# A change to a kernel

A Trainium2 kernel in Tile for eight cores. Each change is traced through the code before it is run; then its result is given, and at the end why.

## The inputs

From the reference program:

~~~python
D_MODEL = 1024
BATCH = 1
SEQ = 256
DEPTH = 2
HEAD_DIM = 64
MLA_HEADS = 6
MLA_NOPE = 64
MLA_ROPE = 32
MLA_V = 64
MLA_Q_LORA = 256
MLA_KV_LORA = 128
NSA_HEADS = 6
NSA_KV_HEADS = 2
NSA_GROUP = NSA_HEADS // NSA_KV_HEADS
NSA_BRANCHES = 3
CMP_LEN = 32
CMP_STRIDE = 16
CMP_HIDDEN = 128
SEL_LEN = 64
SEL_TOPK = 16
WINDOW = 512
SB_HEADS = 4
D_MIX = MLA_HEADS * MLA_V + NSA_HEADS * HEAD_DIM + SB_HEADS * HEAD_DIM
D_FF = 2816
ROPE_THETA = 500000.0
PARTIAL_ROT = HEAD_DIM // 4
Q_BLOCK = 128
EPS = 1e-6
NEG_INF = -1e30
FORCE_SCORE = 1e4
NSA_KV_W = NSA_KV_HEADS * HEAD_DIM
IN_WIDTHS = (MLA_Q_LORA, MLA_KV_LORA, MLA_ROPE,
             NSA_HEADS * HEAD_DIM,
             NSA_KV_W, NSA_KV_W, NSA_KV_W, NSA_KV_W, NSA_KV_W, NSA_KV_W,
             NSA_HEADS * NSA_BRANCHES,
             SB_HEADS * HEAD_DIM, SB_HEADS * HEAD_DIM, SB_HEADS * HEAD_DIM)
D_IN = sum(IN_WIDTHS)
kernel_name = 'hybrid_mla_nsa_stickbreak_macaron'
~~~

The reference program's inputs, by name, type and shape, before any split over the cores:

~~~text
x: bfloat16 [1, 256, 1024]
ffn1_norm: bfloat16 [2, 1024]
ffn1_w_gate: bfloat16 [2, 1024, 2816]
ffn1_w_up: bfloat16 [2, 1024, 2816]
ffn1_w_down: bfloat16 [2, 2816, 1024]
mix_norm: bfloat16 [2, 1024]
w_in: bfloat16 [2, 1024, 2354]
mla_q_norm: bfloat16 [2, 256]
mla_w_uq: bfloat16 [2, 256, 576]
mla_kv_norm: bfloat16 [2, 128]
mla_w_ukv: bfloat16 [2, 128, 768]
nsa_gate_bias: bfloat16 [2, 18]
nsa_cmp_pos_k: bfloat16 [2, 32, 64]
nsa_cmp_w1_k: bfloat16 [2, 2048, 128]
nsa_cmp_w2_k: bfloat16 [2, 128, 64]
nsa_cmp_pos_v: bfloat16 [2, 32, 64]
nsa_cmp_w1_v: bfloat16 [2, 2048, 128]
nsa_cmp_w2_v: bfloat16 [2, 128, 64]
w_out: bfloat16 [2, 1024, 1024]
ffn2_norm: bfloat16 [2, 1024]
ffn2_w_gate: bfloat16 [2, 1024, 2816]
ffn2_w_up: bfloat16 [2, 1024, 2816]
ffn2_w_down: bfloat16 [2, 2816, 1024]
final_norm: bfloat16 [1024]
~~~

## The kernel

This version passes the check below. Parts that the changes do not touch are left out, as marked.

~~~python
import numpy as np
import concourse.bass as bass
from concourse import mybir
BF = mybir.dt.bfloat16
F16 = mybir.dt.float16
F32 = mybir.dt.float32
I32 = mybir.dt.int32
A = mybir.AluOpType
AF = mybir.ActivationFunctionType
MESH = ("core_a", "core_b", "hbm")
GROUPS = [list(range(8))]
BIG = 1e30
EPS = 1e-6
# ... lines 14 to 27 left out
def _tables():
# ... lines 29 to 32 left out
    def rope_tab(tok, rot):
        half = rot // 2
# ... lines 35 to 50 left out
        put(c, "id", np.tile(np.eye(32), (4, 1)))
# ... lines 52 to 59 left out
def kernel(tc, ins, outs):
    nc = tc.nc
    PE, ACT, DVE, POOL, SP = nc.tensor, nc.scalar, nc.vector, nc.gpsimd, nc.sync
# ... lines 63 to 72 left out
        tc.tile_pool(name="ps", bufs=7, space=bass.MemoryType.PSUM) as pp,
        tc.tile_pool(name="psd", bufs=1, space=bass.MemoryType.PSUM) as pd_pool,
        tc.manual_schedule(),
    ):
        def psum(dt=F32, n=512):
            return pp.tile([128, n], dt, name="ps", tag="ps")
        def after(dma, ins_):
            if ins_ is not None:
                tc.add_manual_dep(dma.ins, ins_.ins.name,
                                  mybir.DependencyInfo(mybir.DependencyClass.Sync, mybir.DependencyReason.DATA), reason="pace loads")
            return dma
        W = {}
        def load_gu(key, l, n, hold=None):
            w = W.setdefault(key, {})
            for a, b in (("g", "gate"), ("u", "up")):
                w[a] = wf.tile([128, 8, 352], BF, name="w" + a)
                after(SP.dma_start(out=w[a][:], in_=ins[n + "_w_" + b][l].rearrange("(k p) f -> p k f", p=128)), hold)
        def load_d(key, l, n, hold=None):
            w = W.setdefault(key, {})
            w["d"] = wf.tile([128, 3, 1024], BF, name="wd")
            after(SP.dma_start(out=w["d"][:, 0:2, :], in_=ins[n + "_w_down"][l][0:256, :].rearrange("(m p) f -> p m f", p=128)), hold)
            after(SP.dma_start(out=w["d"][:96, 2, :], in_=ins[n + "_w_down"][l][256:352, :]), hold)
        IN = {"A": (0, 416), "B": (800, 1568), "C": (1842, 2354), "D": (416, 800), "E": (1568, 1842)}
        def load_in(l, parts, hold=None):
            w = W.setdefault(("mix", l), {})
            wi = ins["w_in"][l].rearrange("(k p) f -> p k f", p=128)
            for n in parts:
                a, b = IN[n]
                w[n] = wm.tile([128, 8, b - a], BF, name="wi" + n)
                after(SP.dma_start(out=w[n][:], in_=wi[:, :, a:b]), hold)
        def load_lat(l, hold=None):
            w = W.setdefault(("mix", l), {})
            w["ukv"] = wm.tile([128, 768], BF, name="wukv")
            after(SP.dma_start(out=w["ukv"][:], in_=ins["mla_w_ukv"][l]), hold)
            w["uq"] = wm.tile([128, 2, 576], BF, name="wuq")
            after(SP.dma_start(out=w["uq"][:], in_=ins["mla_w_uq"][l].rearrange("(k p) f -> p k f", p=128)), hold)
        def load_cmp(l, hold=None):
            w = W.setdefault(("mix", l), {})
            w["w1"], w["w2"] = {}, {}
            for t in "kv":
                w["w1"][t] = wm.tile([128, 8, 256], BF, name="w1" + t)
                after(SP.dma_start(out=w["w1"][t][:], in_=ins["nsa_cmp_w1_" + t][l].rearrange("(q p b) f -> p q (b f)", p=128, b=2)), hold)
                w["w2"][t] = wm.tile([128, 64], BF, name="w2" + t)
                after(SP.dma_start(out=w["w2"][t][:], in_=ins["nsa_cmp_w2_" + t][l]), hold)
        def load_out(l, hold=None):
            w = W.setdefault(("mix", l), {})
# ... lines 119 to 128 stand in the diff
        ACT.dma_start(out=c16[:], in_=c16_d[:, :])
        ident, sel = c16[:, 0:128], c16[:, 128:160]
        rows1 = cp.tile([16, 128], BF, name="rows1")
# ... lines 132 to 138 stand in the diff
        for i, n in ((1, "mix_norm"), (2, "ffn2_norm")):
            ACT.dma_start(out=rows[16 * i:16 * i + 16, :], in_=ins[n][:, :].rearrange("l (k p) -> (l k) p", p=128))
# ... lines 141 to 148 stand in the diff
            pid = SP.partition_id()
            SP.dma_start(out=tab[:], in_=tab_d[bass.ds(pid, 1), :, :].rearrange("o p f -> p (o f)"))
        def T(name, rows_=slice(0, 128)):
            a, b = TC[name]
            return tab[rows_, a:b]
        eps = cp.tile([128, 1], F32, name="eps")
        DVE.memset(eps[:], EPS)
        scr = cp.tile([128, 1], F32, name="scr")
        def table(func):
            ACT.activation(scr[:], eps[:], func)
        table(AF.Sqrt)
        ones = {}
        for n in (1024,):
            ones[n] = cp.tile([128, 128], BF, name="ones%d" % n)
            DVE.memset(ones[n][:], 1.0 / n)
        ident_b = cp.tile([128, 128], BF, name="ident_b")
        DVE.tensor_copy(out=ident_b[:], in_=ident)
        xT = cp.tile([128, 8, 32], F32, name="xT")
        ps = psum(BF, 1024)
        for k in range(8):
            PE.transpose(ps[:, 32 * k:32 * k + 32], xin[:, 128 * k:128 * k + 128], ident_b[:32, :32])
        DVE.tensor_copy(out=xT[:].rearrange("p k t -> p (k t)"), in_=ps[:, 0:256])
        colsf = cp.tile([128, 64], F32, name="colsf")
        pcol = cp.tile([128, 2, 32], BF, name="pcol")
        mask = cp.tile([128, 256], F32, name="mask")
        half = cp.tile([128, 256], F32, name="half")
        cmask = cp.tile([128, 16], F32, name="cmask")
        def early_consts():
            ps1 = psum(BF, 1024)
            PE.transpose(ps1[:, 0:16], rows1[:], ident_b[:16, :16])
            DVE.tensor_copy(out=colsf[:, 0:16], in_=ps1[:, 0:16])
        def late_consts():
            ps = psum(BF, 1024)
            PE.transpose(ps[:, 0:64], rows[:], ident_b[:64, :64])
            for b in range(2):
                PE.transpose(ps[:, 64 + 32 * b:96 + 32 * b], prow[:, b::2], ident_b[:32, :32])
# ... lines 185 to 190 left out
            ci = tp.tile([128, 16], F32, name="cs")
# ... lines 192 to 199 left out
        onef = cp.tile([128, 256], F32, name="onef")
        POOL.memset(onef[:], 1.0)
        qnsa = cp.tile([128, 192], F16, name="qnsa")
        POOL.memset(qnsa[:], 0.0)
        qsb = cp.tile([128, 2, 64], F16, name="qsb")
        POOL.memset(qsb[:], 0.0)
        p1 = cp.tile([128, 96], F16, name="p1")
        POOL.memset(p1[:], 0.0)
        ss = cp.tile([128, 1], F32, name="ss")
        POOL.memset(ss[:], 1.0)
        g5 = cp.tile([128, 4, 5], F32, name="g5")
        POOL.memset(g5[:], 0.0)
        xx = cp.tile([128, 2, 2, 4, 6], F16, name="xx")
        nhalf = cp.tile([128, 1], F32, name="nhalf")
        POOL.memset(nhalf[:], -0.5)
        suf = cp.tile([128, 257], F32, name="suf")
        POOL.memset(suf[:, 256:257], 1.0)
        def norm(col, out, mid=None, dummies=2):
# ... lines 218 to 222 left out
            ps = psum()
# ... lines 224 to 238 left out
        def ffn(cc, sems, bufs, col, w, prep=None, mid=None, on_ag=None, on_rs=None):
# ... lines 240 to 244 left out
            for h, s in enumerate((sa0, sa1)):
                inc = cc.remote_dma_broadcast_einops(ev[h][:], hn[:, 4 * h:4 * h + 4, :].rearrange("p k t -> p (k t)"), remote_sem=s, repeat="R p f -> S p R f")
            if on_ag:
                on_ag(hlast)
            for h, s in enumerate((sa0, sa1)):
                cc.wait_inc(s, inc, acquire=[ev[h][:]])
# ... lines 251 to 281 left out
            def down(dt, ms):
                if dt not in pd:
                    pd[dt] = psum()
# ... lines 285 to 287 left out
            def send(dt):
                src = pd[dt][:, 0:256].rearrange("p (r t) -> p r t", r=8)
                dst = snd[dt // 4][:, :, dt % 4, :]
                return ACT.copy(out=dst, in_=src) if dt % 2 else DVE.tensor_copy(out=dst, in_=src)
# ... lines 292 to 300 left out
            for h, s in enumerate((sr0, sr1)):
                inc = cc.remote_dma_broadcast_einops(rc[h][:], snd[h][:].rearrange("p r k t -> p r (k t)"), remote_sem=s, rearrange="R p S f -> S p R f")
            if on_rs:
                on_rs(last)
            warm(3)
            for h, s in enumerate((sr0, sr1)):
                cc.wait_inc(s, inc, acquire=[rc[h][:]])
            arr = None
            for h in range(2):
                if h:
                    warm(1)
                ps = psum()
                for s in range(8):
                    i = PE.matmul(ps[:, 0:128], ident, rc[h][:, s, :], start=s == 0, stop=s == 7)
                    arr = arr or i
# ... lines 316 to 329 stand in the diff
            if dup > 1:
                a, b = (v.unsqueeze(2).to_broadcast([n, nh, dup, w_]) for v in (a, b))
            return DVE.tensor_tensor(out=out, in0=a, in1=b, op=A.add)
        def natural(a):
            return a.rearrange("p (j r i) -> p r j i", j=2, r=8)
        def split(a):
            return a.rearrange("p (r j i) -> p r j i", j=2, r=8)
        def mix(cc, sems, bufs, l, w, late, on_k, on_v, on_h):
            s_k, s_l, s_v, s_h = sems
            evk, evl, evv, evh = bufs
            hn = tp.tile([128, 8, 32], F16, name="hn")
            norm(16 + 8 * l, hn, dummies=6)
            table(AF.Exp)
            wA, wB, wC, wD, wE = (w[n] for n in "ABCDE")
            st = [slice(32 * e, 32 * e + 32) for e in range(4)]
            cols_ = lambda wt, o, n: (lambda k: wt[:, k, o:o + n])
            def strips(srcs, ks=range(8)):
                for k in ks:
                    for e, (ps, rhs, n) in enumerate(srcs):
                        PE.matmul(ps[st[e], 0:n], hn[:, k, :], rhs(k), start=k == 0, stop=k == 7, tile_position=(0, 32 * e))
            def turn(ps_out, x, e, col=0):
                PE.matmul(ps_out, x, ident[st[e], st[e]], start=True, stop=True, tile_position=(32 * e, col))
            pk = psum()
            strips([(pk, cols_(wB, o, 128), 128) for o in (256, 512, 0, 128)])
            h2 = lambda a: a.rearrange("p (g d) -> p g d", g=2)[:, :, 0:16]
            kt = tp.tile([128, 128], F16, name="kt")
            s96 = slice(0, 96)
            rope(h2(kt[s96, :]), h2(pk[s96, 0:128]), s96, T("ck", s96), T("sk", s96), 2, 8, mid=lambda: ACT.copy(out=kt[:], in_=pk[:, 0:128]))
            for q in range(2):
                POOL.tensor_copy(out=xx[:, q, :, :, 0:2], in_=pcol[:, :, 16 * q + 8 * l:16 * q + 8 * l + 8].rearrange("p b (h m) -> p b m h", h=2))
            psb = psum()
            strips([(psb, cols_(wC, 0, 128), 128), (psb, cols_(wC, 128, 128), 128), (psb, cols_(wE, 18, 128), 128), (psb, cols_(wE, 146, 128), 128)])
            ktb = tp.tile([128, 128], F16, name="ktb")
            ACT.copy(out=ktb[:], in_=psb[:, 0:128])
            pn, pgs = psum(), psum()
            strips([(pn, (lambda k, h=h: wD[:, k, :].rearrange("p (g h d) -> p h g d", g=2, h=3)[:, h]), 128) for h in range(3)] + [(pgs, cols_(wE, 0, 18), 18)])
            ptk = psum()
            PE.matmul(ptk[:, 0:64], kt[0:64, :], ident[0:64, 0:64], start=True, stop=True)
            PE.matmul(ptk[:, 64:192], ktb[:], ident, start=True, stop=True)
            kk = tp.tile([128, 128], F16, name="kk")
            ksent = ACT.copy(out=kk[:], in_=ptk[:, 0:128])
            inc_k = cc.remote_dma_broadcast_einops(evk[:], kk[:], remote_sem=s_k, repeat="R p f -> S p R f")
            on_k(ksent)
            nq = tp.tile([96, 128], F16, name="nq")
            rope(h2(nq[:]), h2(pn[s96, 0:128]), s96, T("cq", s96), T("sq", s96), 2, 8, mid=lambda: ACT.activation(nq[:], pn[0:96, 0:128], AF.Copy, scale=-0.125))
            pxs = [psum(), psum()]
            for q in range(2):
                pv4 = pxs[q][:, 0:32].rearrange("p (b m c) -> p b m c", b=2, m=4)
                for c in range(4):
                    g, b = c // 2, c % 2
                    for e in range(4):
                        PE.matmul(pv4[st[e], b, :, 2 * g:2 * g + 2], kt[st[2 + q], 64 * g + b:64 * g + b + 63:2], sel[st[2 + q], 8 * e:8 * e + 8],
                                  start=True, stop=True, tile_position=(64 + 32 * q, 32 * e))
            for q in range(2):
# ... lines 384 to 407 stand in the diff
                for q, t in enumerate("kv"):
                    for hf in range(2):
                        for j in range(8):
                            m, b = j // 2, j % 2
                            PE.matmul(ph[:, 12 * q + 6 * hf:12 * q + 6 * hf + 6], w["w1"][t][:, 4 * hf + m, 128 * b:128 * b + 128], xx[:, q, b, m, :], start=j == 0, stop=j == 7)
                hs = tp.tile([128, 16], F32, name="hs")
                phc = tp.tile([128, 24], F32, name="phc")
                DVE.tensor_copy(out=phc[:], in_=ph[:, 0:24])
                pos = phc[:].rearrange("p (k x) -> p k x", k=2)[:, :, 0:8:7].unsqueeze(3).to_broadcast([128, 2, 2, 4])
# ... lines 417 to 434 stand in the diff
                DVE.tensor_tensor_reduce(out=s[:n], in0=src, in1=mask[:n], scale=1.0, scalar=3e38, op0=A.add, op1=A.min, accum_out=mn[:n])
                sm = tp.tile([128, 1], F32, name="sm_sm", bufs=6)
                p = ap.tile([128, 256], F16, name=name)
                ACT.activation(natural(p[:n]), split(s[:n]), AF.Exp, bias=mn[:n], scale=-1.0, accum_out=sm[:n])
                def fin():
                    DVE.reciprocal(out=sm[:n], in_=sm[:n])
# ... lines 441 to 503 stand in the diff
                ACT.copy(out=qT[:], in_=ptn[:, 0:192])
                pab = psum()
                for i in range(3):
# ... lines 507 to 537 stand in the diff
                PE.matmul(ps[:n, 0:256], qab[:, o:o + n], evl[:, :, 0:32], start=True, stop=False)
                PE.matmul(ps[:n, 0:256], qab[:, o:o + n], evl[:, :, 32:64], start=False, stop=False)
# ... lines 540 to 628 stand in the diff
                        h = 2 * i + e
# ... lines 630 to 653 stand in the diff
            for h in range(6):
                PE.transpose(ps[0:64, 128 * h:128 * h + 128], w["ukv"][:, 128 * h:128 * h + 64], ident_b[:])
            w["ukT"] = wm.tile([64, 6, 128], BF, name="ukT")
            ACT.copy(out=w["ukT"][:].rearrange("p i f -> p (i f)"), in_=ps[0:64, 0:768])
        def seq(*fs):
            def run(trigger):
                for f, *a in fs:
                    f(*a, hold=trigger)
            return run
        tabs = lambda hold: load_tab()
        plan = {
            (0, "ag1"): seq((load_d, ("f1", 0), 0, "ffn1"), (tabs,), (load_in, 0, "BC")),
# ... lines 666 to 681 left out
        evl = cm.tile([128, 8, 96], F16, name="evl")
        evv = cm.tile([128, 8, 128], F16, name="evv")
        evh = cm.tile([128, 8, 16], F32, name="evh")
        fall = [cm.tile([32, 8, 512], BF, name="fall%d" % h) for h in range(2)]
        mixb = [evk, evl, evv, evh]
        bufs = evA + rcA + mixb + fall
        with tc.collective(replica_groups=GROUPS, shared_outs=[b[:] for b in bufs], sems=26) as cc:
            for l in range(2):
                s = cc.sems[12 * l:12 * l + 12]
# ... lines 691 to 698 left out
            for h in range(2):
                ps = psum(BF, 1024)
# ... lines 701 to 704 left out
                inc = cc.remote_dma_broadcast_einops(fall[h][:], fo[:], remote_sem=cc.sems[24 + h], repeat="R p f -> S p R f")
            for h in range(2):
                cc.wait_inc(cc.sems[24 + h], inc, acquire=[fall[h][:]])
                SP.dma_start(out=outs[0][0].rearrange("(r p) d -> p r d", p=32)[:, :, 512 * h:512 * h + 512], in_=fall[h][:])
~~~

## The check

Each version is built for the chip and then run in the instruction-level simulator with its race detector on. The run must end, and the outputs must be finite and agree with the reference within bounds. A version can fail by a data race, a semaphore race, a deadlock, NaN or inf, wrong values, a read of memory that it has not written, or a refusal by the build. The simulator fills memory that was never written with NaN and refuses most reads of bytes that still belong to an earlier tile. Tile gives a tile its slot at its first write; tiles of one tag take their slots in the order in which the code first writes them, while other ready work may be reordered; a deadlock over slots is found when the kernel is built.

## Change 1, to the kernel above

~~~diff
--- before.py
+++ after.py
@@ -119,10 +119,10 @@
             w["o"] = wm.tile([128, 8, 1024], BF, name="wo", tag="wo")
             wo = ins["w_out"][l]
             after(SP.dma_start(out=w["o"][:, 6:8, :], in_=wo[768:1024, :].rearrange("(i p) f -> p i f", p=128)), hold)
-            after(SP.dma_start(out=w["o"][:, 3:6, :], in_=wo[0:384, :].rearrange("(i p) f -> p i f", p=128)), hold)
             for g in range(2):
                 after(SP.dma_start(out=w["o"][64 * g:64 * g + 64, 0:3, :],
                                    in_=wo[384 + 192 * g:576 + 192 * g, :].rearrange("(h d) f -> d h f", d=64)), hold)
+            after(SP.dma_start(out=w["o"][:, 3:6, :], in_=wo[0:384, :].rearrange("(i p) f -> p i f", p=128)), hold)
         xin = ap.tile([32, 1024], BF, name="xin", tag="xio")
         SP.dma_start(out=xin[:], in_=ins["x"][0])
         c16 = cp.tile([128, 160], F16, name="c16")
@@ -132,7 +132,6 @@
         SP.dma_start(out=rows1[:], in_=ins["ffn1_norm"][:, :].rearrange("l (k p) -> (l k) p", p=128))
         rows = cp.tile([64, 128], BF, name="rows")
         prow = cp.tile([32, 256], BF, name="prow")
-        brow = cp.tile([128, 2, 256], BF, name="brow")
         gbias = cp.tile([128, 2, 18], BF, name="gbias")
         DVE.memset(rows[:], 0.0)
         load_gu(("f1", 0), 0, "ffn1")
@@ -141,8 +140,8 @@
         ACT.dma_start(out=rows[48:56, :], in_=ins["final_norm"][:].rearrange("(k p) -> k p", p=128))
         for q, t in enumerate("kv"):
             SP.dma_start(out=prow[16 * q:16 * q + 16, :], in_=ins["nsa_cmp_pos_" + t][:, :, :].rearrange("l (q s) d -> (l q) (s d)", s=4))
-        SP.dma_start(out=brow[64:96, :, 0:128], in_=ins["mla_kv_norm"][:, :].unsqueeze(0).to_broadcast([32, 2, 128]))
-        SP.dma_start(out=brow[96:128, :, :], in_=ins["mla_q_norm"][:, :].unsqueeze(0).to_broadcast([32, 2, 256]))
+        SP.dma_start(out=rows[56:60, :], in_=ins["mla_q_norm"][:, :].rearrange("l (k p) -> (l k) p", p=128))
+        SP.dma_start(out=rows[60:62, :], in_=ins["mla_kv_norm"][:, :])
         SP.dma_start(out=gbias[96:128, :, :], in_=ins["nsa_gate_bias"][:, :].unsqueeze(0).to_broadcast([32, 2, 18]))
         tab = cp.tile([128, TW], F32, name="tab")
         def load_tab():
@@ -316,14 +315,19 @@
                 xs = xT[:, 4 * h:4 * h + 4, :].rearrange("p k t -> p (k t)")
                 DVE.scalar_tensor_tensor(out=xs, in0=ps[:, 0:128], scalar=0.5, in1=xs, op0=A.mult, op1=A.add)
             return first, arr
-        def rope(out, x, ps, cosn, sinn, nh, half, mid=None, dup=1):
+        def rope(out, x, ps, cosn, sinn, nh, half, mid=None, dup=1, rs=None):
             n = ps.stop - ps.start
             t1 = tp.tile([128, 3, 32], F32, name="rp1")
             t2 = tp.tile([128, 3, 32], F32, name="rp2")
             w_ = 2 * half
-            DVE.tensor_tensor(out=t1[ps, 0:nh, 0:w_], in0=x, in1=cosn.unsqueeze(1).to_broadcast([n, nh, w_]), op=A.mult)
-            DVE.tensor_tensor(out=t2[ps, 0:nh, 0:w_].rearrange("p h (e d) -> p h e d", e=2), in0=x.rearrange("p h (e d) -> p h e d", e=2)[:, :, ::-1, :],
-                              in1=sinn.rearrange("p (e d) -> p e d", e=2).unsqueeze(1).to_broadcast([n, nh, 2, half]), op=A.mult)
+            def mul(out, in0, in1):
+                if rs is None:
+                    DVE.tensor_tensor(out=out, in0=in0, in1=in1, op=A.mult)
+                else:
+                    DVE.scalar_tensor_tensor(out=out, in0=in0, scalar=rs, in1=in1, op0=A.mult, op1=A.mult)
+            mul(t1[ps, 0:nh, 0:w_], x, cosn.unsqueeze(1).to_broadcast([n, nh, w_]))
+            mul(t2[ps, 0:nh, 0:w_].rearrange("p h (e d) -> p h e d", e=2), x.rearrange("p h (e d) -> p h e d", e=2)[:, :, ::-1, :],
+                sinn.rearrange("p (e d) -> p e d", e=2).unsqueeze(1).to_broadcast([n, nh, 2, half]))
             if mid:
                 mid()
             a, b = t1[ps, 0:nh, 0:w_], t2[ps, 0:nh, 0:w_]
@@ -384,24 +388,36 @@
                 DVE.tensor_copy(out=xx[:, q, :, :, 2:6].rearrange("p b m c -> p (b m) c"), in_=pxs[q][:, 0:32].rearrange("p (x c) -> p x c", c=4))
             pl = psum()
             for k in range(8):
-                for e, (o, n) in ((2, (256, 160)), (3, (0, 256))):
+                for e, (o, n) in enumerate(((0, 256), (0, 256), (256, 160))):
                     PE.matmul(pl[st[e], 0:n], hn[:, k, :], wA[:, k, o:o + n], start=k == 0, stop=k == 7, tile_position=(0, 32 * e))
-            for e in range(2):
-                DVE.tensor_copy(out=qsb[64 * e:64 * e + 64, :, 32 * e:32 * e + 32], in_=ptk[64 * e:64 * e + 64, 128:192].rearrange("p (i t) -> p i t", i=2))
+            plf = tp.tile([96, 256], F32, name="plf")
+            ACT.copy(out=plf[0:64, :], in_=pl[0:64, 0:256])
+            ACT.copy(out=plf[64:96, 0:160], in_=pl[64:96, 0:160])
+            s64 = slice(0, 64)
+            sqj = tp.tile([96, 256], BF, name="sqj")
+            rl = tp.tile([96, 1], F32, name="rl")
+            def rms(ps, n):
+                ACT.activation(sqj[ps, 0:n], plf[ps, 0:n], AF.Square, scale=n ** -0.5, accum_out=ss[ps, :])
+            def rsq(ps):
+                POOL.tensor_scalar(out=rl[ps, :], in0=ss[ps, :], scalar1=EPS, scalar2=None, op0=A.add)
+                POOL.tensor_tensor(out=rl[ps, :], in0=rl[ps, :], in1=nhalf[ps, :], op=A.pow)
+            rms(st[2], 128)
+            rsq(st[2])
             ptq = psum()
             PE.matmul(ptq[:, 0:96], nq[:], ident[0:96, 0:96], start=True, stop=True)
             for g in range(2):
                 ACT.copy(out=qnsa[64 * g:64 * g + 64, 96 * g:96 * g + 96], in_=ptq[64 * g:64 * g + 64, 0:96])
-            sqj = tp.tile([128, 256], BF, name="sqj")
-            ACT.activation(sqj[st[2], 0:128], pl[st[2], 0:128], AF.Square, scale=128 ** -0.5, accum_out=ss[st[2], :])
-            ACT.activation(sqj[st[3], 0:256], pl[st[3], 0:256], AF.Square, scale=1.0 / 16, accum_out=ss[st[3], :])
-            rl = tp.tile([128, 1], F32, name="rl")
-            hi = slice(64, 128)
-            POOL.tensor_scalar(out=rl[hi, :], in0=ss[hi, :], scalar1=EPS, scalar2=None, op0=A.add)
-            POOL.tensor_tensor(out=rl[hi, :], in0=rl[hi, :], in1=nhalf[hi, :], op=A.pow)
+            rms(s64, 256)
+            for e in range(2):
+                DVE.tensor_copy(out=qsb[64 * e:64 * e + 64, :, 32 * e:32 * e + 32], in_=ptk[64 * e:64 * e + 64, 128:192].rearrange("p (i t) -> p i t", i=2))
             gt = tp.tile([128, 18], F32, name="gt")
             DVE.tensor_tensor(out=gt[st[3], :], in0=pgs[st[3], 0:18], in1=gbias[st[3], l, :], op=A.add)
             ACT.activation(gt[st[3], :], gt[st[3], :], AF.Tanh, scale=0.5)
+            kr = tp.tile([128, 32], F32, name="kr")
+            rope(kr[st[2], :].unsqueeze(1), plf[st[2], 128:160].unsqueeze(1), st[2], T("ckp", st[2]), T("skp", st[2]), 1, 16)
+            kst = tp.tile([128, 64], F16, name="kst")
+            POOL.tensor_copy(out=kst[st[2], 0:32], in_=kr[st[2], :])
+            POOL.tensor_tensor(out=kst[st[2], 32:64], in0=kr[st[2], :], in1=kst[st[2], 0:32], op=A.subtract)
             C = {}
             def hidden():
                 ph = psum()
@@ -417,18 +433,76 @@
                 i = DVE.tensor_tensor(out=hs[:].rearrange("p (k h c) -> p k h c", k=2, h=2), in0=phc[:].rearrange("p (k h c) -> p k h c", k=2, h=2)[:, :, :, 2:6], in1=pos, op=A.add)
                 C["inc"] = cc.remote_dma_broadcast_einops(evh[:], hs[:], remote_sem=s_h, repeat="R p f -> S p R f")
                 on_h(i)
+            def gelu():
+                cc.wait_inc(s_h, C["inc"], acquire=[evh[:]])
+                eh = evh[:].rearrange("p r (k h g c) -> p k g r h c", k=2, h=2, g=2)
+                hx = tp.tile([128, 2, 2, 16], F32, name="hx")
+                hu = tp.tile([128, 2, 2, 16], F32, name="hu")
+                DVE.tensor_tensor(out=hx[:, :, :, 0:16:2], in0=eh[:, :, :, :, 0, 0], in1=eh[:, :, :, :, 1, 1], op=A.add)
+                DVE.tensor_tensor(out=hx[:, :, :, 1:15:2], in0=eh[:, :, :, 0:7, 0, 1], in1=eh[:, :, :, 1:8, 1, 0], op=A.add)
+                xv, uv = (t[:].rearrange("p k g n -> p (k g) n")[:, :, 0:15] for t in (hx, hu))
+                DVE.tensor_tensor(out=uv, in0=xv, in1=xv, op=A.mult)
+                DVE.tensor_scalar(out=uv, in0=uv, scalar1=0.044715, scalar2=1.0, op0=A.mult, op1=A.add)
+                DVE.tensor_tensor(out=uv, in0=uv, in1=xv, op=A.mult)
+                ACT.activation(uv, uv, AF.Tanh, scale=0.7978845608028654)
+                C["xu"] = xv, uv
+            def compressed():
+                xv, uv = C["xu"]
+                g16 = tp.tile([128, 4, 16], F16, name="g16")
+                DVE.scalar_tensor_tensor(out=g16[:, :, 0:15], in0=uv, scalar=1.0, in1=xv, op0=A.add, op1=A.mult)
+                pkc = psum()
+                for g in range(2):
+                    PE.matmul(pkc[64 * g:64 * g + 64, 0:15], w["w2"]["k"][:], g16[:, g, 0:15], start=True, stop=True, tile_position=(0, 64 * g))
+                for g in range(2):
+                    PE.matmul(pkc[0:15, 64 + 64 * g:128 + 64 * g], g16[:, 2 + g, 0:15], w["w2"]["v"][:], start=True, stop=True)
+                kc = C["kc"] = tp.tile([128, 16], F16, name="kc")
+                DVE.tensor_scalar(out=kc[:, 0:15], in0=pkc[:, 0:15], scalar1=0.5, scalar2=None, op0=A.mult)
+                vc = C["vc"] = tp.tile([16, 128], F16, name="vc")
+                DVE.tensor_scalar(out=vc[0:15, :], in0=pkc[0:15, 64:192], scalar1=0.5, scalar2=None, op0=A.mult)
+            def cmp_scores():
+                kc = C["kc"]
+                pcs = psum()
+                PE.matmul(pcs[:, 0:15], qnsa[:, 0:128], kc[:, 0:15], start=True, stop=True)
+                PE.matmul(pcs[0:64, 16:31], qnsa[:, 128:192], kc[:, 0:15], start=True, stop=True)
+                C["sm"] = csm = tp.tile([128, 2], F32, name="csm")
+                POOL.memset(csm[64:128, 1:2], 1.0)
+                C["p"] = []
+                for i, (n, o) in enumerate(((128, 0), (64, 16))):
+                    s = tp.tile([128, 16], F32, name="cs")
+                    mn = tp.tile([128, 1], F32, name="cmn")
+                    DVE.tensor_tensor_reduce(out=s[:n, :15], in0=pcs[:n, o:o + 15], in1=cmask[:n, 0:15], scale=1.0, scalar=3e38,
+                                             op0=A.add, op1=A.min, accum_out=mn[:n])
+                    e_ = tp.tile([128, 16], F16, name="cpe")
+                    ACT.activation(e_[:n, :15], s[:n, :15], AF.Exp, bias=mn[:n], scale=-1.0, accum_out=csm[:n, i:i + 1])
+                    C["p"].append(e_)
+            def cmp_turn():
+                csm = C["sm"]
+                DVE.reciprocal(out=csm[:], in_=csm[:])
+                DVE.tensor_tensor(out=csm[:], in0=csm[:], in1=gate[:, 3:5], op=A.mult)
+                ptC = psum()
+                for i, n in ((0, 128), (1, 64)):
+                    dc = tp.tile([128, 128], F16, name="dc")
+                    DVE.tensor_scalar(out=dc[:n, :n], in0=ident[:n, :n], scalar1=csm[:n, i:i + 1], scalar2=None, op0=A.mult)
+                    PE.matmul(ptC[0:15, 128 * i:128 * i + n], C["p"][i][:n, 0:15], dc[:n, :n], start=True, stop=True)
+                tcm = C["tcm"] = tp.tile([16, 192], F16, name="tcm")
+                DVE.tensor_copy(out=tcm[0:15, :], in_=ptC[0:15, 0:192])
             if not late:
                 hidden()
+            rsq(s64)
+            ptc = psum()
+            for j in range(2):
+                PE.matmul(ptc[:, 32 * j:32 * j + 32], plf[st[0], 128 * j:128 * j + 128], T("id", st[0]), start=True, stop=True, tile_position=(0, 0))
+            cqn = tp.tile([128, 2, 32], F16, name="cqn")
+            DVE.tensor_tensor(out=cqn[:], in0=ptc[:, 0:64].rearrange("p (a t) -> p a t", a=2),
+                              in1=colsf[:, 56 + 2 * l:58 + 2 * l].unsqueeze(2).to_broadcast([128, 2, 32]), op=A.mult)
             cc.wait_inc(s_k, inc_k, acquire=[evk[:]])
             kb = lambda b: evk[:, :, 32 * b:32 * b + 32]
             pS, pA = psum(), psum()
             for i in range(2):
                 PE.matmul(pS[64 * i:64 * i + 64, 0:256], qsb[:, i, :], kb(2 + i), start=True, stop=True, tile_position=(0, 64 * i))
+            z = ap.tile([128, 256], F32, name="sb_z")
+            ACT.activation(z[:], pS[:, 0:256], AF.Tanh, scale=1.0 / 16)
             PE.matmul(pA[:, 0:256], qnsa[:, 0:128], kb(0), start=True, stop=True)
-            pB, pC = psum(), psum()
-            PE.matmul(pB[0:64, 0:256], qnsa[:, 128:192], kb(0), start=True, stop=True, tile_position=(0, 0))
-            PE.matmul(pB[64:128, 0:256], qnsa[:, 0:64], kb(1), start=True, stop=True, tile_position=(0, 64))
-            PE.matmul(pC[:, 0:256], qnsa[:, 64:192], kb(1), start=True, stop=True)
             def softmax(src, n, name, gcol=None):
                 s = tp.tile([128, 256], F32, name="sm_s")
                 mn = tp.tile([128, 1], F32, name="sm_mn")
@@ -441,63 +515,33 @@
                     dg = ap.tile([128, 128], F16, name="dg" + name)
                     if gcol is not None:
                         DVE.tensor_tensor(out=sm[:n], in0=sm[:n], in1=gate[:n, gcol:gcol + 1], op=A.mult)
-                    ACT.activation(dg[:n, :n], ident[:n, :n], AF.Copy, scale=sm[:n])
+                    if gcol is not None:
+                        ACT.activation(dg[:n, :n], ident[:n, :n], AF.Copy, scale=sm[:n])
+                    else:
+                        DVE.tensor_scalar(out=dg[:n, :n], in0=ident[:n, :n], scalar1=sm[:n], scalar2=None, op0=A.mult)
                     return p, dg[:n, :n], n
                 return fin
             def tr(pdn, hf, out):
                 p, dg, n = pdn
                 PE.matmul(out, p[:n, 128 * hf:128 * hf + 128], dg, start=True, stop=True)
-            z = ap.tile([128, 256], F32, name="sb_z")
-            ACT.activation(z[:], pS[:, 0:256], AF.Tanh, scale=1.0 / 16)
             fA = softmax(pA[:, 0:256], 128, "pA", 0)
-            fB = softmax(pB[:, 0:256], 128, "pB", 1)
-            kr = tp.tile([128, 32], F32, name="kr")
-            rope(kr[st[2], :].unsqueeze(1), pl[st[2], 128:160].unsqueeze(1), st[2], T("ckp", st[2]), T("skp", st[2]), 1, 16)
-            kst = tp.tile([128, 64], F16, name="kst")
-            POOL.tensor_copy(out=kst[st[2], 0:32], in_=kr[st[2], :])
-            POOL.tensor_tensor(out=kst[st[2], 32:64], in0=kr[st[2], :], in1=kst[st[2], 0:32], op=A.subtract)
-            lat = tp.tile([128, 128], F32, name="lat")
-            lh = tp.tile([128, 2, 256], F16, name="lh")
-            DVE.scalar_tensor_tensor(out=lh[st[3], 0, :], in0=pl[st[3], 0:256], scalar=rl[st[3], :], in1=brow[st[3], l, :], op0=A.mult, op1=A.mult)
-            DVE.scalar_tensor_tensor(out=lat[st[2], :], in0=pl[st[2], 0:128], scalar=rl[st[2], :], in1=brow[st[2], l, 0:128], op0=A.mult, op1=A.mult)
-            DVE.tensor_copy(out=lh[st[2], 0, 0:128], in_=lat[st[2], :])
-            DVE.tensor_tensor(out=lh[st[2], 1, 0:128], in0=lat[st[2], :], in1=lh[st[2], 0, 0:128], op=A.subtract)
-            pvv = psum()
-            strips([(pvv, cols_(wB, 384, 128), 128), (pvv, cols_(wB, 640, 128), 128), (pvv, cols_(wC, 256, 128), 128), (pvv, cols_(wC, 384, 128), 128)])
-            ptc = psum()
-            for j in range(2):
-                turn(ptc[:, 32 * j:32 * j + 32], lh[st[3], 0, 128 * j:128 * j + 128], 3)
-            ptl = psum()
-            for i in range(2):
-                turn(ptl[:, 32 * i:32 * i + 32], lh[st[2], i, 0:128], 2)
-            turn(ptl[64:128, 64:96], kst[st[2], :], 2, 64)
-            cqn = tp.tile([128, 2, 32], F16, name="cqn")
-            DVE.tensor_copy(out=cqn[:].rearrange("p a t -> p (a t)"), in_=ptc[:, 0:64])
-            ACT.copy(out=p1[:, 0:64], in_=ptl[:, 0:64])
-            lsent = ACT.copy(out=p1[64:128, 64:96], in_=ptl[64:128, 64:96])
-            inc_l = cc.remote_dma_broadcast_einops(evl[:], p1[:], remote_sem=s_l, repeat="R p f -> S p R f")
-            vv = tp.tile([128, 128], F16, name="vv")
-            vsent = ACT.copy(out=vv[:], in_=pvv[:, 0:128])
-            inc_v = cc.remote_dma_broadcast_einops(evv[:], vv[:], remote_sem=s_v, repeat="R (s p) f -> S (R p) s f", sizes={"p": 16})
-            on_v(vsent)
-            POOL.tensor_scalar(out=gt[st[3], :], in0=gt[st[3], :], scalar1=0.5, scalar2=0.5, op0=A.mult, op1=A.add)
-            gsrc = gt[st[3], :].rearrange("p (h b) -> p h b", b=3)
-            for b, (h0, n, br, d0) in ((0, (0, 4, 1, 0)), (1, (4, 2, 1, 0)), (1, (0, 2, 2, 2)), (2, (2, 4, 2, 0)), (3, (0, 4, 0, 0)), (4, (4, 2, 0, 0))):
-                POOL.tensor_copy(out=g5[st[3], d0:d0 + n, b], in_=gsrc[:, h0:h0 + n, br])
-            s64 = slice(0, 64)
             qT = tp.tile([128, 192], F16, name="qT")
             qab = tp.tile([128, 192], F16, name="qab")
+            pB = psum()
+            PE.matmul(pB[0:64, 0:256], qnsa[:, 128:192], kb(0), start=True, stop=True, tile_position=(0, 0))
+            PE.matmul(pB[64:128, 0:256], qnsa[:, 0:64], kb(1), start=True, stop=True, tile_position=(0, 64))
+            pm = psum()
             def mla_q1():
-                pm = psum()
                 for k in range(2):
                     for e in range(2):
                         PE.matmul(pm[st[e], 0:288], cqn[:, k, :], w["uq"][:, k, 288 * e:288 * e + 288], start=k == 0, stop=k == 1, tile_position=(0, 32 * e))
+            def mla_q2():
                 pm3 = pm[s64, 0:288].rearrange("p (i c) -> p i c", i=3)
                 qc = tp.tile([64, 3, 128], F16, name="qc")
                 rope(qc[:, :, 64:128].rearrange("p i (a c) -> p i a c", a=2), pm3[:, :, 64:96], s64, T("cqp", s64), T("sqp", s64), 3, 16,
-                     mid=lambda: ACT.copy(out=qc[:, :, 0:64], in_=pm3[:, :, 0:64]), dup=2)
+                     mid=lambda: ACT.activation(qc[:, :, 0:64], pm3[:, :, 0:64], AF.Copy, scale=rl[s64, :]), dup=2, rs=rl[s64, :])
                 return qc
-            def mla_q2(qc):
+            def mla_q3(qc):
                 ptn = psum()
                 for i in range(3):
                     PE.matmul(ptn[:, 64 * i:64 * i + 64], qc[:, i, :], ident[0:64, 0:64], start=True, stop=True)
@@ -507,31 +551,55 @@
                     for e in range(2):
                         o = 64 * i + 32 * e
                         PE.matmul(pab[:, o:o + 32], w["ukT"][:, 3 * e + i, :], qT[0:64, o:o + 32], start=True, stop=True)
-                return pab
-            def mla_q3(pab):
                 ACT.activation(qab[:], pab[:, 0:192], AF.Copy, scale=-(96 ** -0.5))
-            qc = mla_q1()
+            if not late:
+                mla_q1()
+            lat = tp.tile([128, 128], F32, name="lat")
+            DVE.tensor_scalar(out=lat[st[2], :], in0=plf[st[2], 0:128], scalar1=rl[st[2], :], scalar2=None, op0=A.mult)
+            ptl = psum()
+            PE.matmul(ptl[:, 0:32], lat[st[2], :], T("id", st[2]), start=True, stop=True, tile_position=(64, 0))
+            turn(ptl[64:128, 64:96], kst[st[2], :], 2, 64)
+            gkv = colsf[:, 60 + l:61 + l]
+            ACT.activation(p1[:, 0:32], ptl[:, 0:32], AF.Copy, scale=gkv)
+            ACT.copy(out=p1[64:128, 64:96], in_=ptl[64:128, 64:96])
+            DVE.scalar_tensor_tensor(out=p1[:, 32:64], in0=ptl[:, 0:32], scalar=gkv, in1=p1[:, 0:32], op0=A.mult, op1=A.subtract)
+            fB = softmax(pB[:, 0:256], 128, "pB", 1)
+            pvv = psum()
+            strips([(pvv, cols_(wB, 384, 128), 128), (pvv, cols_(wB, 640, 128), 128), (pvv, cols_(wC, 256, 128), 128), (pvv, cols_(wC, 384, 128), 128)])
+            vv = tp.tile([128, 128], F16, name="vv")
+            vsent = ACT.copy(out=vv[:], in_=pvv[:, 0:128])
+            inc_l = cc.remote_dma_broadcast_einops(evl[:], p1[:], remote_sem=s_l, repeat="R p f -> S p R f")
+            inc_v = cc.remote_dma_broadcast_einops(evv[:], vv[:], remote_sem=s_v, repeat="R (s p) f -> S (R p) s f", sizes={"p": 16})
+            on_v(vsent)
+            if not late:
+                qc = mla_q2()
+            pC = psum()
+            PE.matmul(pC[:, 0:256], qnsa[:, 64:192], kb(1), start=True, stop=True)
+            if not late:
+                mla_q3(qc)
+            POOL.tensor_scalar(out=gt[st[3], :], in0=gt[st[3], :], scalar1=0.5, scalar2=0.5, op0=A.mult, op1=A.add)
+            gsrc = gt[st[3], :].rearrange("p (h b) -> p h b", b=3)
+            for b, (h0, n, br, d0) in ((0, (0, 4, 1, 0)), (1, (4, 2, 1, 0)), (1, (0, 2, 2, 2)), (2, (2, 4, 2, 0)), (3, (0, 4, 0, 0)), (4, (4, 2, 0, 0))):
+                POOL.tensor_copy(out=g5[st[3], d0:d0 + n, b], in_=gsrc[:, h0:h0 + n, br])
+            fC = softmax(pC[:, 0:256], 128, "pC", 2)
             sg = ap.tile([128, 256], F32, name="sb_s")
             DVE.scalar_tensor_tensor(out=sg[:], in0=z[:], scalar=1.0, in1=half[:], op0=A.add, op1=A.mult)
             rem = ap.tile([128, 256], F32, name="sb_r")
             POOL.tensor_scalar(out=rem[:], in0=sg[:], scalar1=-1.0, scalar2=1.0, op0=A.mult, op1=A.add)
-            fC = softmax(pC[:, 0:256], 128, "pC", 2)
             if late:
+                mla_q1()
                 prep_mix(l, w)
+                mla_q3(mla_q2())
+                hidden()
             pg = psum()
             for e in range(4):
                 PE.matmul(pg[st[e], 0:5], T("id", st[3]), g5[st[3], e, :], start=True, stop=True, tile_position=(96, 32 * e))
-            pab = mla_q2(qc)
-            DVE.tensor_tensor_scan(out=suf[:, 255::-1], data0=rem[:, ::-1], data1=onef[:], initial=1.0, op0=A.mult, op1=A.mult)
-            mla_q3(pab)
             gate = tp.tile([128, 5], F32, name="gate")
             DVE.tensor_copy(out=gate[:], in_=pg[:, 0:5])
             DVE.tensor_tensor(out=gate[:, 3:5], in0=gate[:, 3:5], in1=T("cval").to_broadcast([128, 2]), op=A.mult)
+            DVE.tensor_tensor_scan(out=suf[:, 255::-1], data0=rem[:, ::-1], data1=onef[:], initial=1.0, op0=A.mult, op1=A.mult)
             pa = ap.tile([128, 256], F16, name="pa")
             POOL.tensor_tensor(out=natural(pa[:]), in0=split(sg[:]), in1=split(suf[:, 1:257]), op=A.mult)
-            if late:
-                hidden()
-            dA, dB, dC = fA(), fB(), fC()
             cc.wait_inc(s_l, inc_l, acquire=[evl[:]])
             pM1, pM2 = psum(), psum()
             for ps, n, o in ((pM1, 128, 0), (pM2, 64, 128)):
@@ -540,89 +608,65 @@
                 PE.matmul(ps[:n, 0:256], qT[64:128, o:o + n], evl[64:128, :, 64:96], start=False, stop=True)
             ck16 = tp.tile([128, 256], F16, name="ck16")
             POOL.tensor_copy(out=natural(ck16[:]), in_=evl[:, :, 0:32].rearrange("p r (j i) -> p r j i", j=2))
-            ptS = psum(F16, 1024)
-            for hf in range(2):
-                PE.transpose(ptS[:, 128 * hf:128 * hf + 128], pa[:, 128 * hf:128 * hf + 128], ident)
-            ta = ap.tile([128, 256], F16, name="ta")
-            ACT.copy(out=ta[:], in_=ptS[:, 0:256])
-            cc.wait_inc(s_h, C["inc"], acquire=[evh[:]])
-            eh = evh[:].rearrange("p r (k h g c) -> p k g r h c", k=2, h=2, g=2)
-            hx = tp.tile([128, 2, 2, 16], F32, name="hx")
-            hu = tp.tile([128, 2, 2, 16], F32, name="hu")
-            DVE.tensor_tensor(out=hx[:, :, :, 0:16:2], in0=eh[:, :, :, :, 0, 0], in1=eh[:, :, :, :, 1, 1], op=A.add)
-            DVE.tensor_tensor(out=hx[:, :, :, 1:15:2], in0=eh[:, :, :, 0:7, 0, 1], in1=eh[:, :, :, 1:8, 1, 0], op=A.add)
-            xv, uv = (t[:].rearrange("p k g n -> p (k g) n")[:, :, 0:15] for t in (hx, hu))
-            DVE.tensor_tensor(out=uv, in0=xv, in1=xv, op=A.mult)
-            DVE.tensor_scalar(out=uv, in0=uv, scalar1=0.044715, scalar2=1.0, op0=A.mult, op1=A.add)
-            DVE.tensor_tensor(out=uv, in0=uv, in1=xv, op=A.mult)
-            ACT.activation(uv, uv, AF.Tanh, scale=0.7978845608028654)
+            if not late:
+                gelu()
+                compressed()
+                cmp_scores()
             fM1 = softmax(pM1[:, 0:256], 128, "pM1")
-            g16 = tp.tile([128, 4, 16], F16, name="g16")
-            DVE.scalar_tensor_tensor(out=g16[:, :, 0:15], in0=uv, scalar=1.0, in1=xv, op0=A.add, op1=A.mult)
+            dA, dB, dC = fA(), fB(), fC()
             fM2 = softmax(pM2[0:64, 0:256], 64, "pM2")
-            pkc = psum()
-            for g in range(2):
-                PE.matmul(pkc[64 * g:64 * g + 64, 0:15], w["w2"]["k"][:], g16[:, g, 0:15], start=True, stop=True, tile_position=(0, 64 * g))
-            for g in range(2):
-                PE.matmul(pkc[0:15, 64 + 64 * g:128 + 64 * g], g16[:, 2 + g, 0:15], w["w2"]["v"][:], start=True, stop=True)
             tn = ap.tile([128, 2, 384], F16, name="tn")
             pts = [psum(), psum()]
             for hf in range(2):
                 for i, f in enumerate((dA, dB, dC)):
                     tr(f, hf, pts[hf][:, 128 * i:128 * i + 128])
-            kc = tp.tile([128, 16], F16, name="kc")
-            DVE.tensor_scalar(out=kc[:, 0:15], in0=pkc[:, 0:15], scalar1=0.5, scalar2=None, op0=A.mult)
-            vc = tp.tile([16, 128], F16, name="vc")
-            DVE.tensor_scalar(out=vc[0:15, :], in0=pkc[0:15, 64:192], scalar1=0.5, scalar2=None, op0=A.mult)
-            pcs = psum()
-            PE.matmul(pcs[:, 0:15], qnsa[:, 0:128], kc[:, 0:15], start=True, stop=True)
-            PE.matmul(pcs[0:64, 16:31], qnsa[:, 128:192], kc[:, 0:15], start=True, stop=True)
+            ptS = psum(F16, 1024)
+            for hf in range(2):
+                PE.transpose(ptS[:, 128 * hf:128 * hf + 128], pa[:, 128 * hf:128 * hf + 128], ident)
+            ta = ap.tile([128, 256], F16, name="ta")
+            ACT.copy(out=tn[:, 0, :], in_=pts[0][:, 0:384])
+            ACT.copy(out=ta[:], in_=ptS[:, 0:256])
+            DVE.tensor_copy(out=tn[:, 1, :], in_=pts[1][:, 0:384])
             vm = ap.tile([128, 2, 384], F16, name="vm")
             wv = w["ukv"][:].rearrange("p (h x) -> p h x", h=6)[:, :, 64:128]
             pvm = [psum(), psum()]
             for tt in range(2):
                 PE.matmul(pvm[tt][:, 0:384], ck16[:, 128 * tt:128 * tt + 128], wv, start=True, stop=True)
-            ACT.copy(out=tn[:, 0, :], in_=pts[0][:, 0:384])
-            csm = tp.tile([128, 2], F32, name="csm")
-            POOL.memset(csm[64:128, 1:2], 1.0)
-            pcm = []
-            for i, (n, o) in enumerate(((128, 0), (64, 16))):
-                s = tp.tile([128, 16], F32, name="cs")
-                mn = tp.tile([128, 1], F32, name="cmn")
-                DVE.tensor_tensor_reduce(out=s[:n, :15], in0=pcs[:n, o:o + 15], in1=cmask[:n, 0:15], scale=1.0, scalar=3e38,
-                                         op0=A.add, op1=A.min, accum_out=mn[:n])
-                e_ = tp.tile([128, 16], F16, name="cpe")
-                ACT.activation(e_[:n, :15], s[:n, :15], AF.Exp, bias=mn[:n], scale=-1.0, accum_out=csm[:n, i:i + 1])
-                pcm.append(e_)
+            ACT.copy(out=vm[:, 0, :], in_=pvm[0][:, 0:384])
+            if late:
+                gelu()
+                compressed()
+                cmp_scores()
             dM = [fM1(), fM2()]
-            DVE.tensor_copy(out=tn[:, 1, :], in_=pts[1][:, 0:384])
+            DVE.tensor_copy(out=vm[:, 1, :], in_=pvm[1][:, 0:384])
             ptM = psum()
             for hf in range(2):
                 for i, f in enumerate(dM):
                     tr(f, hf, ptM[:, 192 * hf + 128 * i:192 * hf + 128 * i + f[2]])
-            ACT.copy(out=vm[:, 0, :], in_=pvm[0][:, 0:384])
-            DVE.reciprocal(out=csm[:], in_=csm[:])
-            DVE.tensor_tensor(out=csm[:], in0=csm[:], in1=gate[:, 3:5], op=A.mult)
-            ptC = psum()
-            for i, n in ((0, 128), (1, 64)):
-                dc = tp.tile([128, 128], F16, name="dc")
-                DVE.tensor_scalar(out=dc[:n, :n], in0=ident[:n, :n], scalar1=csm[:n, i:i + 1], scalar2=None, op0=A.mult)
-                PE.matmul(ptC[0:15, 128 * i:128 * i + n], pcm[i][:n, 0:15], dc[:n, :n], start=True, stop=True)
-            DVE.tensor_copy(out=vm[:, 1, :], in_=pvm[1][:, 0:384])
             tm = ap.tile([128, 384], F16, name="tm")
             ACT.copy(out=tm[:], in_=ptM[:, 0:384])
-            tcm = tp.tile([16, 192], F16, name="tcm")
-            DVE.tensor_copy(out=tcm[0:15, :], in_=ptC[0:15, 0:192])
+            cmp_turn()
             table(AF.Sqrt)
             cc.wait_inc(s_v, inc_v, acquire=[evv[:]])
             o16 = ap.tile([128, 8, 32], F16, name="o16")
-            po = psum()
+            pq = psum()
             for i in range(2):
                 for tt in range(2):
                     for e in range(2):
                         h = 2 * i + e
-                        PE.matmul(po[64 * e:64 * e + 64, 96 + 32 * i:128 + 32 * i], evv[:, 2 * (2 + i) + tt, 64 * e:64 * e + 64],
+                        PE.matmul(pq[64 * e:64 * e + 64, 96 + 32 * i:128 + 32 * i], evv[:, 2 * (2 + i) + tt, 64 * e:64 * e + 64],
                                   ta[:, 128 * tt + 32 * h:128 * tt + 32 * h + 32], start=tt == 0, stop=tt == 1, tile_position=(0, 64 * e))
+            for b in range(2):
+                for tt in range(2):
+                    for g in range(2):
+                        PE.matmul(pq[64 * g:64 * g + 64, 0:96], evv[:, 2 * b + tt, 64 * g:64 * g + 64], tn[:, tt, 192 * b + 96 * g:192 * b + 96 * g + 96],
+                                  start=b == 0 and tt == 0, stop=False, tile_position=(0, 64 * g))
+            tcm, vc = C["tcm"], C["vc"]
+            for g in range(2):
+                PE.matmul(pq[64 * g:64 * g + 64, 0:96], vc[0:15, 64 * g:64 * g + 64], tcm[0:15, 96 * g:96 * g + 96], start=False, stop=True, tile_position=(0, 64 * g))
+            DVE.tensor_copy(out=o16[:, 6:8, :].rearrange("p k t -> p (k t)"), in_=pq[:, 96:160])
+            DVE.tensor_copy(out=o16[:, 0:3, :].rearrange("p k t -> p (k t)"), in_=pq[:, 0:96])
+            po = psum()
             for i in range(3):
                 for tt in range(2):
                     for e in range(2):
@@ -630,24 +674,15 @@
                         o = 192 * tt + 32 * (2 * (h % 3) + h // 3)
                         PE.matmul(po[64 * e:64 * e + 64, 32 * i:32 * i + 32], vm[:, tt, 64 * h:64 * h + 64], tm[:, o:o + 32],
                                   start=tt == 0, stop=tt == 1, tile_position=(0, 64 * e))
-            DVE.tensor_copy(out=o16[:, 3:8, :].rearrange("p k t -> p (k t)"), in_=po[:, 0:160])
-            pq = psum()
-            for b in range(2):
-                for tt in range(2):
-                    for g in range(2):
-                        PE.matmul(pq[64 * g:64 * g + 64, 0:96], evv[:, 2 * b + tt, 64 * g:64 * g + 64], tn[:, tt, 192 * b + 96 * g:192 * b + 96 * g + 96],
-                                  start=b == 0 and tt == 0, stop=False, tile_position=(0, 64 * g))
-            for g in range(2):
-                PE.matmul(pq[64 * g:64 * g + 64, 0:96], vc[0:15, 64 * g:64 * g + 64], tcm[0:15, 96 * g:96 * g + 96], start=False, stop=True, tile_position=(0, 64 * g))
-            ACT.copy(out=o16[:, 0:3, :].rearrange("p k t -> p (k t)"), in_=pq[:, 0:96])
+            ACT.copy(out=o16[:, 3:6, :].rearrange("p k t -> p (k t)"), in_=po[:, 0:96])
             xs = lambda hf: xT[:, 4 * hf:4 * hf + 4, :].rearrange("p k t -> p (k t)")
             pw = [psum(), psum()]
-            for ks in (range(3, 8), range(0, 3)):
+            for ks in ((6, 7, 0, 1, 2), (3, 4, 5)):
                 for hf in range(2):
                     for dt in range(4):
                         for k in ks:
-                            PE.matmul(pw[hf][:, 32 * dt:32 * dt + 32], w["o"][:, k, 512 * hf + 128 * dt:512 * hf + 128 * dt + 128], o16[:, k, :], start=k == 3 and dt == 0, stop=k == 2 and dt == 3)
-                    if ks[0] == 0:
+                            PE.matmul(pw[hf][:, 32 * dt:32 * dt + 32], w["o"][:, k, 512 * hf + 128 * dt:512 * hf + 128 * dt + 128], o16[:, k, :], start=k == 6 and dt == 0, stop=k == 5 and dt == 3)
+                    if ks[0] == 3:
                         DVE.tensor_tensor(out=xs(hf), in0=pw[hf][:, 0:128], in1=xs(hf), op=A.add)
         def prep_mix(l, w):
             ps = psum(BF, 1024)
~~~

### Trace

1. Hunks in order.
   - `load_out`: three DMAs of `w["o"]` reordered.
   - `brow` [128,2,256] removed; the norm weights go to `rows[56:60]` and `rows[60:62]`.
   - `rope`: new `rs`, giving `scalar_tensor_tensor`.
   - Latents: `pl` strips 0,1,2; new `plf`; `sqj`, `rl` become 96 rows; `kr`, `kst` move up.
   - New functions `gelu`, `compressed`, `cmp_scores`, `cmp_turn`; `cqn` formed from `ptc`.
   - `softmax` diagonal on DVE when ungated; `pB`, `pC`, `pm` issued later; `mla_q1/2/3` split; `p1` built from fp32 `lat`; late branch regrouped.
   - Tail: `pq` holds columns 0:160, `po` 0:96; `pw` order is 6,7,0,1,2 then 3,4,5.

2. `w["o"]`: the DMAs write slices 6:8, 0:3 and 3:6, all disjoint, so the full tile is still covered. `pw` now wants 6,7,0,1,2 first, which matches. Closed.

3. Who writes columns 56 to 61 of `colsf`? `rows` is [64,128] and `DVE.memset(rows[:], 0.0)` precedes the DMAs. `mla_q_norm` [2,256] as `(l k) p` gives four rows: layer 0 at 56,57 and layer 1 at 58,59; `mla_kv_norm` gives 60,61. The final norm ends at row 55, so nothing overlaps. `PE.transpose(ps[:, 0:64], rows[:], ...)` turns all 64 rows. The copy into `colsf` is among lines 185 to 190, left out. It is untouched by the diff and `colsf` is 64 wide; whether it reaches column 63 is not shown. The readers `colsf[:, 56 + 2 * l:58 + 2 * l]` and `colsf[:, 60 + l:61 + l]` match the rows.

4. `pl`: e=0 and 1 both take wA columns 0:256 (the q latent twice), e=2 takes 256:416. Tile positions are (0,0), (0,32), (0,64), one quadrant each. The Trainium skill's PSUM page says a first matmul clears bits per bank and quadrant, so the strips do not disturb each other. `plf` is written at [0:64,0:256] and [64:96,0:160]. Reads: `rms(st[2],128)`, `rms(s64,256)`, rope 128:160, `lat` 0:128, `ptc` rows 0:32. All are inside the written area.

5. `rl`: does any read precede its write? `rsq(st[2])` fills 64:96 before `lat`; `rsq(s64)` fills 0:64 before `mla_q2`. POOL reads only SBUF (`ss`, `nhalf`, `rl`), so its lack of PSUM access is respected.

6. Is the late scaling right? `cqn` is raw latent times weight; the per-token factor commutes through `uq`. `pm` rows 32e+t hold token t for e=0,1, and `rl[0:64]` holds the factor twice because of the duplicated strip. The nope part gets it through `scale=rl[s64, :]`, and both rope products through `rs`. Each part is scaled exactly once.

7. Transposes by identity: `lhsT=plf[st[0], ...]` is fp32, [32,128]; `T("id", st[0])` is fp32, [32,32], from `np.tile(np.eye(32), (4, 1))`. The output is [128,32], row position 0. For `lat[st[2]]` the row position is 64, matching partition 64. Both operands are fp32, as with the older `pg` matmul. `ptl[64:128,64:96]` starts another group in the same bank, but columns 0:32 are already complete and only bits are cleared.

8. `p1`: columns 0:32 are fp16 of `ptl*gkv`; columns 32:64 are the product minus that fp16, the remainder; rows 64:128 of 64:96 hold the rope key. DVE takes only one PSUM input. The send follows all three writes, and Tile tracks its read of `p1`. `lsent` has no printed later user.

9. `rope` with `rs`: are the operands legal for `scalar_tensor_tensor`? `pm3` is the only PSUM tensor, and `rl` and the table start at partition 0. The second product has free dims [3,2,16] with e reversed: for in0 strides 96, -16, 1, which cannot merge. For `tensor_tensor` the Trainium skill's scalar-operand page gives three 3-D patterns without an immediate; for the three-operand form with a scalar it states no dimension limit. The other printed uses have at most two free dims. This remains an open build risk, with no line that shows a refusal.

10. PSUM slots, seven. At `pl`: `pgs`, `ptk`, `pl` live (3). `pl` goes after the `plf` copies; `ptk` after `qsb`; `pgs` after `gt`. `pS`, `pA` go at `z` and `fA`. Not late: `pB`, `pm`, `ptl` (3), then `pvv` in place of `pB` and `ptl`; later `pC` with `ptn`, `pab` (3). Late: `pm` is first written after `fC` has read `pC`; then the `prep_mix` tile, `ptn`, `pab`, `ph`. Then `pM1`, `pM2`, `pkc`, `pcs` (4). In the late branch `fM1` and `fM2` free theirs before `pts`, `ptS`, `pvm` (5) and `pkc`. No new first write needs a slot whose last reader comes later in the code.

11. Names at call time: `cmp_turn` reads `gate` and `C["p"]`; it runs after `gate` is assigned and after `cmp_scores` in either branch. The `fA`, `fB`, `fC` closures also run after `gate`. `mla_q3` uses `w["ukT"]`; in the late branch `prep_mix(l, w)` comes between `mla_q1()` and `mla_q3`. In the early branch `w["uq"]` is now read before `on_v`; the plan entries are left out, but `load_lat` loads `ukv` and `uq` together and `prep_mix` must already have used `ukv`.

12. Semaphores: the wait on `s_h` comes after `hidden()` in both branches, and `s_l`, `s_v` sends precede their waits. Every core runs one sequence and no wait precedes its own send. `evh` is consumed before the mixer output is formed, and its dedicated semaphore is unchanged.

13. `pq`: the stick-break groups fill 96:160 and finish. Then for each g the first matmul with b=0, tt=0 clears the bits of its quadrants; the data of 96:160 stays, since only bits are cleared. The later accumulations touch only 0:96 and end with `tcm`. `o16` 6:8 and 0:3 are copied from it, `po` gives 3:6: all eight slices are written.

14. `pw`: k=6, dt=0 starts and clears the bank; k=7,0,1,2 add. dt=1, k=6 finds clear bits and overwrites. The second pass over 3,4,5 adds, with stop at k=5, dt=3. The residual add runs only when `ks[0] == 3`. Each k counts once.

15. Space: `brow` (1 KiB) and `lh` (1 KiB a buffer) leave, `plf` (1 KiB a buffer) arrives. There is no growth in total.

16. No fault is certain. The riskiest accesses are the three-dim `scalar_tensor_tensor` in `rope`, which no printed line refuses, and `colsf` columns 56 to 61, whose source is closed by the 64-row transpose except for one unseen copy. The forecast is a pass, with a build refusal as the main alternative.

Verdict before the run: it passes the check (chance of passing: 68 in 100).

### Result

The version was refused by the build.

~~~text
AssertionError: scalar_tensor_tensor: in0 lowers to [[512, 64], [96, 3], [-16, 2], [1, 16]], which has 3 free dimensions of more than one element; the compiler back end takes at most two besides the partition dimension (contiguous dimensions merge: slice or rearrange the operand so that they do, or issue one scalar_tensor_tensor per outer index) (the compiler back end: "ScalarTensorTensor instruction requires 2D or 3D inputs")
~~~

## Trying a fix

Step 9: the message's in0 is that step's reversed view of `pm3` (partition step 512 is a 512-column fp32 PSUM row), passed by `mla_q2` with `rs`. Its [96, 3], [-16, 2], [1, 16] cannot merge, so that product must go out once per head; the other printed calls need none.

~~~diff
--- before.py
+++ after.py
@@ -327,6 +327,12 @@
                     DVE.scalar_tensor_tensor(out=out, in0=in0, scalar=rs, in1=in1, op0=A.mult, op1=A.mult)
             mul(t1[ps, 0:nh, 0:w_], x, cosn.unsqueeze(1).to_broadcast([n, nh, w_]))
-            mul(t2[ps, 0:nh, 0:w_].rearrange("p h (e d) -> p h e d", e=2), x.rearrange("p h (e d) -> p h e d", e=2)[:, :, ::-1, :],
-                sinn.rearrange("p (e d) -> p e d", e=2).unsqueeze(1).to_broadcast([n, nh, 2, half]))
+            o2 = t2[ps, 0:nh, 0:w_].rearrange("p h (e d) -> p h e d", e=2)
+            x2 = x.rearrange("p h (e d) -> p h e d", e=2)[:, :, ::-1, :]
+            s2 = sinn.rearrange("p (e d) -> p e d", e=2)
+            if rs is None:
+                mul(o2, x2, s2.unsqueeze(1).to_broadcast([n, nh, 2, half]))
+            else:
+                for i in range(nh):
+                    mul(o2[:, i], x2[:, i], s2)
             if mid:
                 mid()
~~~

Each head's in0 keeps only [-16, 2] and [1, 16], and the three calls cover the same 96 columns of `t2`. The callers without `rs` keep their single `tensor_tensor`. The patch adds no tile or PSUM slot. The remaining risk is a fault that the refusal hid: the unseen copy into `colsf` columns 56 to 61, the slot order in the late branch, or the numerical bounds. A pass is more likely than not. Chance of passing: 77 in 100.

The patched version passed the check.

The run confirms that the refusal is gone and that the per-head calls give correct values in the simulator; the patched version was not run on a chip. The patch cures the fault for the check. It gives up the single instruction for the second product, now three. The try's "must go out once per head" is too strong: `mla_q2` could also scale the rope columns in a copy and call `rope` without `rs`, giving up the fused scaling.

## Why change 1 failed

The deciding rule comes from the build's message: `scalar_tensor_tensor` takes at most two free dimensions of more than one element besides the partition dimension, counted after contiguous ones merge. Before the change this product was a `DVE.tensor_tensor` over the same kind of reversed view, and that version passes: the instruction changed, not the view.

On a chip. The build refuses this version, so no program exists and nothing reaches a chip.

The trace in hindsight. Step 9 reached the exact place and left it as "an open build risk, with no line that shows a refusal"; step 16 turned that into a pass.

A missing refusal was weighed as if it were permission. Nothing printed showed that what `tensor_tensor` accepts carries over to the form with a scalar. The Trainium skill's scalar-operand page gives the layout with three 3-D patterns no immediate, while some of the kernel's other printed calls, such as the one with `scalar=0.5`, give `scalar_tensor_tensor` one, so that layout could not be taken over. Step 9 itself noted that "The other printed uses have at most two free dims". An operand with more free dimensions than any printed use of its instruction deserved more weight than a forecast of 68 for a pass left it.

Step 10 also never counts `ptq` or `ptc`, so its slot tally is incomplete. Step 1 says that `pm` is issued later; that holds only for the late branch. In the other branch `mla_q1()` now comes before `pvv` and `on_v`, where before it came after both. The failure turns on neither step, and the patched version built and passed.

To carry over. When a change replaces `tensor_tensor` by `scalar_tensor_tensor`, count for every caller the free dimensions left after merging; by this message more than two are refused, and a reversed middle dimension does not merge.
